# A change to a kernel

A Trainium2 kernel in raw Bass for eight cores. Each change is traced through the code before it is run; then its result is given, and at the end why.

## The inputs

From the reference program:

~~~python
D_MODEL = 1024
BATCH = 8
SEQ = 8192
DEPTH = 1
DEC_BATCH = 32
DEC_SEQ = 2048
PAST_LEN = 128
MIX_WIDTH = D_MODEL
W_A = MIX_WIDTH // 2
W_B = MIX_WIDTH - W_A
HEAD_DIM = 64
N_HEADS_A = W_A // HEAD_DIM
N_HEADS_B = W_B // HEAD_DIM
CONV_A = 3
CONV_B = 31
RMS_EPS = 1e-6
LN_EPS = 1e-5
IN_COLS = 4 * W_A + 3 * W_B
SPLITS = (W_A, 2 * W_A, 3 * W_A, 4 * W_A, 4 * W_A + W_B, 4 * W_A + 2 * W_B)
kernel_name = "hybrid_gated_conv_conformer_encoder"
def setup_inputs(seed: int = 0) -> dict:
    key = jax.random.key(seed)
    ks = jax.random.split(key, 16)
    f32 = jnp.float32
    D = D_MODEL
    x_prompt = jax.random.normal(ks[0], (BATCH, SEQ, D), f32)
    x_sample = jax.random.normal(ks[1], (DEC_BATCH, DEC_SEQ, D), f32)
    c_prompt = jax.random.normal(ks[2], (BATCH, D), f32)
    c_sample = jax.random.normal(ks[3], (DEC_BATCH, D), f32)
    norm_g = 1.0 + 0.02 * jax.random.normal(ks[4], (DEPTH, D), f32)
    w_ada = jax.random.normal(ks[5], (DEPTH, D, 3 * D), f32) * (D ** -0.5)
    b_ada = 0.02 * jax.random.normal(ks[6], (DEPTH, 3 * D), f32)
    w_in = jax.random.normal(ks[7], (DEPTH, D, IN_COLS), f32) * (D ** -0.5)
    conv_a_w = jax.random.normal(ks[8], (DEPTH, CONV_A, W_A), f32) * (CONV_A ** -0.5)
    conv_b_w = jax.random.normal(ks[9], (DEPTH, CONV_B, W_B), f32) * (CONV_B ** -0.5)
    conv_b_b = 0.02 * jax.random.normal(ks[10], (DEPTH, W_B), f32)
    ln_g = 1.0 + 0.02 * jax.random.normal(ks[11], (DEPTH, W_B), f32)
    ln_b = 0.02 * jax.random.normal(ks[12], (DEPTH, W_B), f32)
    w_out = jax.random.normal(ks[13], (DEPTH, MIX_WIDTH, D), f32) * (MIX_WIDTH ** -0.5)
    final_g = 1.0 + 0.02 * jax.random.normal(ks[14], (D,), f32)
    return {"x_prompt": x_prompt, "x_sample": x_sample, "c_prompt": c_prompt, "c_sample": c_sample,
            "norm_g": norm_g, "w_ada": w_ada, "b_ada": b_ada, "w_in": w_in,
            "conv_a_w": conv_a_w, "conv_b_w": conv_b_w, "conv_b_b": conv_b_b,
            "ln_g": ln_g, "ln_b": ln_b, "w_out": w_out, "final_g": final_g}
~~~

## The kernel

This version passes the check below. Parts that the changes do not touch are left out, as marked.

~~~python
import contextlib
import numpy as np
import concourse.bass as bass
import concourse.mybir as mybir
from concourse.bass_utils import run_bass_kernel_spmd
F32 = mybir.dt.float32
BF16 = mybir.dt.bfloat16
AF = mybir.ActivationFunctionType
ALU = mybir.AluOpType
D = 1024
NT = 512
WA_ = 512
INC = 3584
KB = 31
KA = 3
RMS_EPS = 1e-6
LN_EPS = 1e-5
N_CORES = 8
SEQ_TILES = (16, 4, 4, 4, 4)
class Tracker:
    ENGINES = ("tensor", "vector", "scalar", "gpsimd", "sync")
    def __init__(self, nc, stack):
# ... lines 23 to 36 left out
    def _sem(self, key):
        if key not in self.sems:
            self.nsem += 1
            self.sems[key] = self.stack.enter_context(self.nc.semaphore("sm%d" % self.nsem))
            self.count[key] = 0
        return self.sems[key]
    def _need(self, eng, evs):
        need = {}
        for ev in evs:
# ... lines 46 to 50 left out
        for k, v in need.items():
            if self.waited[eng].get(k, 0) >= v:
                continue
            self.waited[eng][k] = v
            sem = self.sems[k]
            self.streams[eng].append(lambda e, sem=sem, v=v: e.wait_ge(sem, v))
    def _deps(self, eng, reads, writes):
        evs = []
        for b in reads:
# ... lines 60 to 64 left out
    def _touch(self, reads, writes):
# ... lines 66 to 68 left out
        for b in writes:
            self.touch[b] = self.clock
    def op(self, eng, fn, reads=(), writes=(), signal=True):
        self._touch(reads, writes)
        self._need(eng, self._deps(eng, reads, writes))
        self.pending[eng].append((tuple(reads), tuple(writes)))
        if signal:
            self.count[eng] += 1
            v = self.count[eng]
            sem = self.sems[eng]
            self.streams[eng].append(lambda e, fn=fn, sem=sem: fn(e).then_inc(sem, 1))
            ev = (eng, v)
            for rs, ws in self.pending[eng]:
                for b in rs:
                    self.readers.setdefault(b, []).append(ev)
                for b in ws:
                    self.lastw[b] = ev
                    self.readers[b] = []
            self.pending[eng] = []
        else:
            self.streams[eng].append(lambda e, fn=fn: fn(e))
    def dma(self, eng, fn, reads=(), writes=(), semkey=None):
        self._touch(reads, writes)
        self._sem(semkey)
        self._need(eng, self._deps(eng, reads, writes))
        self.count[semkey] += 16
        v = self.count[semkey]
        sem = self.sems[semkey]
        self.streams[eng].append(lambda e, fn=fn, sem=sem: fn(e).then_inc(sem, 16))
        ev = (semkey, v)
        for b in reads:
            self.readers.setdefault(b, []).append(ev)
        for b in writes:
            self.lastw[b] = ev
            self.readers[b] = []
        return ev
# ... lines 105 to 110 left out
                def body(e, stream=stream):
                    for f in stream:
                        f(e)
                getattr(block, name)(body)
class Ring:
    def __init__(self, name, bufs, tracker):
        self.name, self.bufs, self.t = name, bufs, tracker
        self.pinned = set()
    def next(self, pin=False):
        cands = [j for j in range(len(self.bufs)) if j not in self.pinned]
        j = min(cands, key=lambda j: self.t.touch.get((self.name, j), -1 + 0.001 * j))
        self.t.clock += 1
        self.t.touch[(self.name, j)] = self.t.clock
        if pin:
            self.pinned.add(j)
        return self.bufs[j], (self.name, j)
    def unpin(self, key):
        self.pinned.discard(key[1])
def build_nc(seq_tiles=SEQ_TILES):
# ... lines 130 to 138 left out
    x_d = nc.dram_tensor("x", [ntiles * NT, D], F32, kind="ExternalInput").ap()
    cT_d = nc.dram_tensor("cT", [D, nseq], F32, kind="ExternalInput").ap()
    ng_d = nc.dram_tensor("ngT", [128, 8], F32, kind="ExternalInput").ap()
    wada_d = nc.dram_tensor("w_ada", [D, 3 * D], F32, kind="ExternalInput").ap()
    bada_d = nc.dram_tensor("b_ada", [1, 3 * D], F32, kind="ExternalInput").ap()
    win_d = nc.dram_tensor("w_in", [D, INC], F32, kind="ExternalInput").ap()
    ca_d = nc.dram_tensor("caT", [128, 4 * KA], F32, kind="ExternalInput").ap()
    wsel_d = nc.dram_tensor("wsel", [128, 4 * 2 * 16], F32, kind="ExternalInput").ap()
    cbb_d = nc.dram_tensor("cbbT", [128, 4], F32, kind="ExternalInput").ap()
    lng_d = nc.dram_tensor("lngT", [128, 4], F32, kind="ExternalInput").ap()
    lnb_d = nc.dram_tensor("lnbT", [128, 4], F32, kind="ExternalInput").ap()
    wout_d = nc.dram_tensor("w_out", [D, D], F32, kind="ExternalInput").ap()
    fg_d = nc.dram_tensor("fg", [1, D], F32, kind="ExternalInput").ap()
    y_d = nc.dram_tensor("y", [ntiles * NT, D], F32, kind="ExternalOutput").ap()
    gate_d = nc.dram_tensor("gate_scratch", [nseq, D], F32).ap()
    with contextlib.ExitStack() as st:
        def sb(name, shape, dt):
            return st.enter_context(nc.sbuf_tensor(name, shape, dt))
        def ps(name, shape, dt):
            return st.enter_context(nc.psum_tensor(name, shape, dt))
        T = Tracker(nc, st)
        w_in_sb = sb("w_in_sb", [128, 8, INC], BF16)
        w_out_sb = sb("w_out_sb", [128, 8, D], BF16)
        WC = sb("WC", [128, 4, 2, 16, 64], BF16)
        Cc2 = sb("Cc2", [128, 64], F32)
        wsel = sb("wsel_sb", [128, 4, 2, 16], F32)
        caH = sb("caH", [128, 4 * KA], F32)
        Bm = sb("Bm", [128, 128], BF16)
        ident = sb("ident", [128, 128], BF16)
        identf = sb("identf", [128, 128], F32)
        Cm = sb("Cm", [128, 128], F32)
        ones = sb("ones", [128, 8], F32)
        mhalf = sb("mhalf", [128, 4], F32)
        cT_sb = sb("cT_sb", [128, 8, nseq], F32)
# ... lines 173 to 175 left out
        caT = sb("caT_sb", [128, 4 * KA], F32)
        cbb = sb("cbb_sb", [128, 4], F32)
        lng = sb("lng_sb", [128, 4], F32)
        lnb = sb("lnb_sb", [128, 4], F32)
        qg = sb("qg", [128, 4], F32)
        qb = sb("qb", [128, 4], F32)
        cbs = sb("cbs", [128, 4], F32)
        gsT = sb("gsT", [128, 8, nseq], F32)
        shT = sb("shT", [128, 8, nseq], F32)
# ... lines 185 to 187 left out
        gb2 = sb("gb2", [128, 2, NT], BF16)
        dmy = sb("dmy", [128, 2], F32)
        hT = sb("hT", [128, 8, NT], BF16)
        yT = sb("yT", [128, 8, NT], BF16)
        u_sb = [sb("u%d" % i, [128, 4, 2, NT + 30], BF16) for i in range(2)]
        t1_sb = [sb("t1%d" % i, [128, 4, NT + 2], BF16) for i in range(2)]
        ga = sb("ga", [128, 4, NT], BF16)
        gb = sb("gb", [128, 4, NT], BF16)
        sqr = Ring("sq", [sb("sq%d" % i, [128, NT], BF16) for i in range(2)], T)
        ssA = sb("ssA", [128, 4], F32)
# ... lines 198 to 202 left out
        XB = Ring("xb", [sb("xb%d" % i, [128, D], F32) for i in range(8)], T)
        TP = Ring("tp", [sb("tp%d" % i, [128, NT], F32) for i in range(5)], T)
        PB = Ring("pb", [ps("pb%d" % i, [128, NT], F32) for i in range(6)], T)
        ptr_t = [ps("ptr%d" % i, [128, 2 * NT], BF16) for i in range(2)]
        PTR = Ring("ptr", [ptr_t[0][:, 0:NT], ptr_t[1][:, 0:NT]], T)
        cur = {"eidx": 0}
        def mk_ident(t, key):
            T.op("gpsimd", lambda e: e.memset(t[:], 0.0), writes=[key])
            T.op("gpsimd", lambda e: e.affine_select(out=t[:], in_=t[:], compare_op=ALU.not_equal, fill=1.0,
                                                     base=0, pattern=[[-1, 128]], channel_multiplier=1),
                 reads=[key], writes=[key])
        wcnt = {"n": 0}
        def load_w_block(kind, blk):
            for kc in range(8):
                load_w_piece(kind, blk, kc)
        def load_w_piece(kind, blk, kc):
            if True:
                stg, skey = TP.next()
# ... lines 221 to 235 left out
        mk_ident(identf, "identf")
        def mk_block(t, key, val, diag=None):
            T.op("gpsimd", lambda e: e.memset(t[:], val), writes=[key])
            T.op("gpsimd", lambda e: e.affine_select(out=t[:, 0:64], in_=t[:, 0:64], compare_op=ALU.is_ge, fill=0.0,
                                                     base=63, pattern=[[0, 64]], channel_multiplier=-1),
                 reads=[key], writes=[key])
            T.op("gpsimd", lambda e: e.affine_select(out=t[:, 64:128], in_=t[:, 64:128], compare_op=ALU.is_ge, fill=0.0,
                                                     base=-64, pattern=[[0, 64]], channel_multiplier=1),
                 reads=[key], writes=[key])
            if diag is not None:
                T.op("gpsimd", lambda e: e.affine_select(out=t[:], in_=t[:], compare_op=ALU.not_equal, fill=diag,
                                                         base=0, pattern=[[-1, 128]], channel_multiplier=1),
                     reads=[key], writes=[key])
        mk_block(Cm, "Cm", -1.0 / 64, diag=63.0 / 64)
        mk_block(Bm, "Bm", 1.0 / 64)
        T.op("gpsimd", lambda e: e.tensor_tensor(out=Cc2[:], in0=Cm[:, 0:64], in1=Cm[:, 64:128], op=ALU.add), reads=["Cm"], writes=["Cc2"])
        for i_ in range(2):
            T.op("gpsimd", lambda e, i_=i_: e.memset(u_sb[i_][:], 0.0), writes=[("u", i_)] + [("us", i_, j_) for j_ in range(4)])
        T.op("gpsimd", lambda e: e.memset(ones[:], 1.0), writes=["ones"])
        T.op("gpsimd", lambda e: e.memset(mhalf[:], -0.5), writes=["mhalf"])
        small = [(cT_sb, cT_d.rearrange("(k p) s -> p k s", p=128), "cT"), (ngT, ng_d, "ngT"), (caT, ca_d, "caT"),
                 (wsel, wsel_d.rearrange("p (j h q) -> p j h q", j=4, h=2), "wsel"), (cbb, cbb_d, "cbb"), (lng, lng_d, "lng"), (lnb, lnb_d, "lnb")]
        for t, d, key in small:
            T.dma("sync", lambda e, t=t, d=d: e.dma_start(out=t[:], in_=d), writes=[key], semkey=("ld", key))
        bstage = [(fg_bc, "fg_bc"), (gate_bc[0], ("gate_bc", 0)), (gate_bc[1], ("gate_bc", 1))]
        for q, (t, key) in enumerate(bstage):
# ... lines 262 to 275 left out
        def a_compute(i):
            for sub in range(4):
                xbuf, xkey = a_prep.bufs[sub]
                T.op("scalar", lambda e, xbuf=xbuf, sub=sub: e.activation(out=xs[:, sub, :], in_=xbuf[:], func=AF.Square,
                                                                          accum_out=ssA[:, sub:sub + 1]),
                     reads=[xkey], writes=[("xs", sub), "ssA"])
            T.op("vector", lambda e: e.tensor_scalar(out=msA[:], in0=ssA[:], scalar1=1.0 / D, scalar2=RMS_EPS, op0=ALU.mult, op1=ALU.add),
                 reads=["ssA"], writes=["msA"])
            T.op("gpsimd", lambda e: e.tensor_tensor(out=rsA[:], in0=msA[:], in1=mhalf[:], op=ALU.pow), reads=["msA", "mhalf"], writes=["rsA"])
            for sub in range(4):
                xbuf, xkey = a_prep.bufs[sub]
                T.op("gpsimd", lambda e, xbuf=xbuf, sub=sub: e.tensor_scalar(out=xs[:, sub, :], in0=xbuf[:], scalar1=rsA[:, sub:sub + 1],
                                                                             scalar2=1.0, op0=ALU.mult, op1=ALU.mult),
                     reads=[xkey, "rsA"], writes=[("xs", sub)])
                XB.unpin(xkey)
        def a_prep(i):
            a_load(i)
            a_compute(i)
# ... lines 294 to 328 left out
        def between():
            for _ in range(2):
                if first_pieces:
                    load_w_piece(*first_pieces.pop(0))
# ... lines 333 to 361 left out
        T.op("tensor", lambda e: e.matmul(bank_cb[:, 0:4], lhsT=Cm[:], rhs=cbb[:], start=True, stop=True),
             reads=["Cm", "cbb"], writes=[bkey_cb])
        T.op("vector", lambda e: e.tensor_copy(out=cbs[:], in_=bank_cb[:, 0:4]), reads=[bkey_cb], writes=["cbs"])
        T.op("vector", lambda e: e.tensor_scalar(out=caH[:], in0=caT[:], scalar1=0.5, scalar2=None, op0=ALU.mult), reads=["caT"], writes=["caH"])
        T.op("vector", lambda e: e.tensor_scalar(out=qg[:], in0=lng[:], scalar1=0.25, scalar2=None, op0=ALU.mult), reads=["lng"], writes=["qg"])
        T.op("vector", lambda e: e.tensor_scalar(out=qb[:], in0=lnb[:], scalar1=0.25, scalar2=None, op0=ALU.mult), reads=["lnb"], writes=["qb"])
        def build_conv_w():
            n_w = 0
            for j in range(4):
                for h in range(2):
                    for q in range(16):
                        eng = "vector" if (n_w % 2 == 0) else "gpsimd"
                        n_w += 1
                        T.op(eng, lambda e, j=j, h=h, q=q: e.tensor_scalar(out=WC[:, j, h, q, :], in0=Cc2[:], scalar1=wsel[:, j, h, q:q + 1],
                                                                           scalar2=0.5, op0=ALU.mult, op1=ALU.mult),
                             reads=["Cc2", "wsel"], writes=[("WC", j, h, q)])
        def load_gate(s):
            g = gate_bc[s % 2]
            T.dma("sync", lambda e, g=g, s=s: e.dma_start(out=g[:], in_=gate_d[s:s + 1, :].partition_broadcast(128)),
                  reads=["gate_d"], writes=[("gate_bc", s % 2)], semkey=("ld_gate", s % 2))
        def a_T(i):
            for kc in range(8):
                a_T_group(i, kc)
        def a_T_group(i, kc):
            s = tile_seq[i]
            if True:
                pt, pkey = PTR.next()
                for sub in range(4):
                    T.op("tensor", lambda e, pt=pt, sub=sub, kc=kc: e.transpose(out=pt[:, sub * 128:(sub + 1) * 128],
                                                                                in_=xs[:, sub, kc * 128:(kc + 1) * 128],
                                                                                identity=ident[:]),
                         reads=[("xs", sub), "ident"], writes=[pkey], signal=(sub == 3))
                if kc % 2 == 0:
                    T.op("scalar", lambda e, pt=pt, kc=kc, s=s: e.activation(out=hT[:, kc, :], in_=pt, func=AF.Identity,
                                                                            scale=gsT[:, kc, s:s + 1], bias=shT[:, kc, s:s + 1]),
                         reads=[pkey, "gsT", "shT"], writes=[("hT", kc)])
                else:
                    T.op("vector", lambda e, pt=pt, kc=kc, s=s: e.tensor_scalar(out=hT[:, kc, :], in0=pt, scalar1=gsT[:, kc, s:s + 1],
                                                                               scalar2=shT[:, kc, s:s + 1], op0=ALU.mult, op1=ALU.add),
                         reads=[pkey, "gsT", "shT"], writes=[("hT", kc)])
        hT_keys = [("hT", kc) for kc in range(8)]
        def mm1(col0):
            bank, bkey = PB.next()
            for kc in range(8):
                T.op("tensor", lambda e, bank=bank, kc=kc: e.matmul(bank[:], lhsT=w_in_sb[:, kc, col0:col0 + 128], rhs=hT[:, kc, :],
                                                                    start=(kc == 0), stop=(kc == 7)),
                     reads=[("w_in", col0 // NT), ("hT", kc)], writes=[bkey], signal=(kc == 7))
            return bank, bkey
        def b1(i):
            slot = i % 2
            u, t1 = u_sb[slot], t1_sb[slot]
            for j in range(4):
                bank, bkey = mm1(2560 + j * 128)
                th, tkey = TP.next()
                T.op("scalar", lambda e, th=th, bank=bank: e.activation(out=th[:], in_=bank[:], func=AF.Tanh, scale=0.5),
                     reads=[bkey], writes=[tkey])
                bank2, bkey2 = mm1(2048 + j * 128)
                for h in range(2):
                    T.op("vector", lambda e, th=th, bank2=bank2, j=j, h=h: e.scalar_tensor_tensor(
                        out=u[64 * h:64 * h + 64, j, h, 15:15 + NT], in0=th[64 * h:64 * h + 64, :], scalar=1.0,
                        in1=bank2[64 * h:64 * h + 64, :], op0=ALU.add, op1=ALU.mult),
                        reads=[tkey, bkey2], writes=[("u", slot)])
            for j in range(4):
                bank, bkey = mm1(0 + j * 128)
                ain, akey = TP.next()
                T.op("scalar", lambda e, ain=ain, bank=bank: e.activation(out=ain[:], in_=bank[:], func=AF.Copy), reads=[bkey], writes=[akey])
                bank2, bkey2 = mm1(1024 + j * 128)
                T.op("vector", lambda e, ain=ain, bank2=bank2, j=j: e.tensor_tensor(out=t1[:, j, 1:1 + NT], in0=bank2[:], in1=ain[:], op=ALU.mult),
                     reads=[akey, bkey2], writes=[("t1", slot)])
            up, t1p = u_sb[1 - slot], t1_sb[1 - slot]
            if tile_first[i]:
                T.op("gpsimd", lambda e: e.memset(u[:, :, :, 0:15], 0.0), writes=[("u", slot)])
                T.op("gpsimd", lambda e: e.memset(t1[:, :, 0:1], 0.0), writes=[("t1", slot)])
            else:
                T.op("gpsimd", lambda e: e.tensor_copy(out=u[:, :, :, 0:15], in_=up[:, :, :, NT:NT + 15]), reads=[("u", 1 - slot)], writes=[("u", slot)])
                T.op("gpsimd", lambda e: e.tensor_copy(out=up[:, :, :, NT + 15:NT + 30], in_=u[:, :, :, 15:30]), reads=[("u", slot)], writes=[("u", 1 - slot)])
                T.op("gpsimd", lambda e: e.tensor_copy(out=t1[:, :, 0:1], in_=t1p[:, :, NT:NT + 1]), reads=[("t1", 1 - slot)], writes=[("t1", slot)])
                T.op("gpsimd", lambda e: e.tensor_copy(out=t1p[:, :, NT + 1:NT + 2], in_=t1[:, :, 1:2]), reads=[("t1", slot)], writes=[("t1", 1 - slot)])
            if tile_last[i]:
                T.op("gpsimd", lambda e: e.memset(u[:, :, :, NT + 15:NT + 30], 0.0), writes=[("u", slot)])
                T.op("gpsimd", lambda e: e.memset(t1[:, :, NT + 1:NT + 2], 0.0), writes=[("t1", slot)])
        def b2_a(j):
            bank, bkey = mm1(1536 + j * 128)
            th, tkey = TP.next()
            T.op("scalar", lambda e, th=th, bank=bank: e.activation(out=th[:], in_=bank[:], func=AF.Tanh, scale=0.5), reads=[bkey], writes=[tkey])
            T.op("vector", lambda e, th=th, bank=bank: e.scalar_tensor_tensor(out=th[:], in0=th[:], scalar=1.0, in1=bank[:], op0=ALU.add, op1=ALU.mult),
                 reads=[tkey, bkey], writes=[tkey])
            bank2, bkey2 = mm1(512 + j * 128)
            T.op("vector", lambda e, th=th, bank2=bank2, j=j: e.tensor_tensor(out=ga[:, j, :], in0=bank2[:], in1=th[:], op=ALU.mult),
                 reads=[tkey, bkey2], writes=[("ga", j)])
        def gbuf(i, j):
            if j < 2 or i % 2 == 0:
                return gb[:, j, :], ("gb", j)
            return gb2[:, j - 2, :], ("gb2", j)
        def b2_b(i, j):
            gdst, gkey = gbuf(i, j)
            bank, bkey = mm1(3072 + j * 128)
            th, tkey = TP.next()
            T.op("scalar", lambda e, th=th, bank=bank: e.activation(out=th[:], in_=bank[:], func=AF.Tanh, scale=0.5), reads=[bkey], writes=[tkey])
            T.op("vector", lambda e, th=th, bank=bank: e.scalar_tensor_tensor(out=gdst, in0=th[:], scalar=1.0, in1=bank[:], op0=ALU.add, op1=ALU.mult),
                 reads=[tkey, bkey], writes=[gkey])
        def conv_a(i, j):
            slot = i % 2
            t1 = t1_sb[slot]
            acc, akey = TP.next()
            T.op("vector", lambda e: e.tensor_scalar(out=acc[:], in0=t1[:, j, 0:NT], scalar1=caH[:, j * KA:j * KA + 1], scalar2=None, op0=ALU.mult),
                 reads=[("t1", slot), "caH"], writes=[akey])
            for k in (1, 2):
                T.op("vector", lambda e, k=k: e.scalar_tensor_tensor(out=acc[:], in0=t1[:, j, k:k + NT], scalar=caH[:, j * KA + k:j * KA + k + 1],
                                                                   in1=acc[:], op0=ALU.mult, op1=ALU.add),
                     reads=[("t1", slot), "caH", akey], writes=[akey])
            T.op("vector", lambda e: e.tensor_tensor(out=yT[:, j, :], in0=acc[:], in1=ga[:, j, :], op=ALU.mult),
                 reads=[akey, ("ga", j)], writes=[("yT", j)])
        def us_dma(i):
            slot = i % 2
            u = u_sb[slot]
            for h in range(2):
                a, b = 64 * h, 64 * (1 - h)
                for j in range(4):
                    T.dma("sync", lambda e, a=a, b=b, h=h, j=j: e.dma_start(out=u[b:b + 64, j, h, 0:NT + 29], in_=u[a:a + 64, j, h, 1:NT + 30]),
                          reads=[("u", slot)], writes=[("us", slot, j)], semkey=("usd", slot, h, j))
        def conv_b(i, j):
            slot = i % 2
            u = u_sb[slot]
            bank, bkey = PB.next()
            for q in range(16):
                for h in range(2):
                    T.op("tensor", lambda e, bank=bank, q=q, h=h: e.matmul(
                        bank[64 * h:64 * h + 64, :], lhsT=WC[:, j, h, q, :], rhs=u[:, j, h, 2 * q:2 * q + NT],
                        start=(q == 0), stop=(q == 15), tile_position=(0, 64 * h)),
                        reads=[("WC", j, h, q), ("u", slot), ("us", slot, j)], writes=[bkey], signal=(q == 15 and h == 1))
            sq, skey = sqr.next()
            T.op("scalar", lambda e, sq=sq, bank=bank: e.activation(out=sq[:], in_=bank[:], func=AF.Square, bias=cbs[:, j:j + 1], scale=1.0),
                 reads=[bkey, "cbs"], writes=[skey])
            cc, ckey = TP.next(pin=True)
            T.op("scalar", lambda e, cc=cc, bank=bank: e.activation(out=cc[:], in_=bank[:], func=AF.Identity, bias=cbs[:, j:j + 1], scale=1.0),
                 reads=[bkey, "cbs"], writes=[ckey])
            return cc, ckey, sq, skey
        def ln_pair(ti, items):
            st_ = []
            for (j, cc, ckey, sq, skey) in items:
                vb, vkey = PB.next()
                T.op("tensor", lambda e, vb=vb, sq=sq: e.matmul(vb[:], lhsT=Bm[:], rhs=sq[:], start=True, stop=True), reads=["Bm", skey], writes=[vkey])
                r, rkey = TP.next(pin=True)
                st_.append((j, cc, ckey, vb, vkey, r, rkey))
            T.op("scalar", lambda e: e.activation(out=dmy[:, 0:1], in_=ones[:, 0:1], func=AF.Ln), reads=["ones"], writes=["dmy0"])
            for (j, cc, ckey, vb, vkey, r, rkey) in st_:
                T.op("scalar", lambda e, r=r, vb=vb: e.activation(out=r[:], in_=vb[:], func=AF.Ln, bias=LN_EPS, scale=1.0), reads=[vkey], writes=[rkey])
                T.op("scalar", lambda e, r=r: e.activation(out=r[:], in_=r[:], func=AF.Exp, scale=-0.5), reads=[rkey], writes=[rkey])
            T.op("scalar", lambda e: e.activation(out=dmy[:, 1:2], in_=ones[:, 0:1], func=AF.Tanh), reads=["ones"], writes=["dmy1"])
            for (j, cc, ckey, vb, vkey, r, rkey) in st_:
                T.op("vector", lambda e, r=r, cc=cc: e.tensor_tensor(out=r[:], in0=cc[:], in1=r[:], op=ALU.mult),
                     reads=[ckey, rkey], writes=[rkey])
                T.op("vector", lambda e, r=r, j=j: e.tensor_scalar(out=r[:], in0=r[:], scalar1=qg[:, j:j + 1], scalar2=qb[:, j:j + 1], op0=ALU.mult, op1=ALU.add),
                     reads=[rkey, "qg", "qb"], writes=[rkey])
            for (j, cc, ckey, vb, vkey, r, rkey) in st_:
                T.op("scalar", lambda e, cc=cc, r=r: e.activation(out=cc[:], in_=r[:], func=AF.Tanh, scale=2.0), reads=[rkey], writes=[ckey])
            for (j, cc, ckey, vb, vkey, r, rkey) in st_:
                T.op("vector", lambda e, cc=cc, r=r: e.scalar_tensor_tensor(out=cc[:], in0=cc[:], scalar=1.0, in1=r[:], op0=ALU.add, op1=ALU.mult),
                     reads=[ckey, rkey], writes=[ckey])
                TP.unpin(rkey)
                gsrc, gkey = gbuf(ti, j)
                T.op("gpsimd", lambda e, cc=cc, j=j, gsrc=gsrc: e.tensor_tensor(out=yT[:, 4 + j, :], in0=cc[:], in1=gsrc, op=ALU.mult),
                     reads=[ckey, gkey], writes=[("yT", 4 + j)])
                TP.unpin(ckey)
        def d_loads(i):
            row0 = i * NT
            for sub in range(4):
                xbuf, xkey = XB.next(pin=True)
                T.dma("sync", lambda e, xbuf=xbuf, r=row0 + sub * 128: e.dma_start(out=xbuf[:], in_=x_d[r:r + 128, :]),
                      writes=[xkey], semkey=("xl", xkey[1]))
                d_loads.bufs[sub] = (xbuf, xkey)
        d_loads.bufs = [None] * 4
        def stage_d(i, nxt=None):
            s = tile_seq[i]
            g = gate_bc[s % 2]
# ... lines 538 to 580 left out
        for i in range(ntiles + 1):
# ... lines 582 to 597 left out
            if prev_ok:
                us_dma(i - 1)
# ... lines 600 to 602 left out
                c0 = (0,) + conv_b(i - 1, 0)
                T.op("scalar", lambda e: e.activation(out=dmy[:, 0:1], in_=ones[:, 0:1], func=AF.Ln), reads=["ones"], writes=["dmy0"])
                c1 = (1,) + conv_b(i - 1, 1)
                conv_a(i - 1, 2)
                conv_a(i - 1, 3)
                ln_pair(i - 1, [c0, c1])
                c2 = (2,) + conv_b(i - 1, 2)
            if cur_ok:
                b2_a(0)
            if prev_ok:
                c3 = (3,) + conv_b(i - 1, 3)
            if cur_ok:
                b2_a(1)
            if prev_ok:
                ln_pair(i - 1, [c2, c3])
            if cur_ok and i + 1 < ntiles:
                a_compute(i + 1)
            if cur_ok:
# ... lines 621 to 634 left out
def _core_inputs(k, x_prompt, x_sample, c_prompt, c_sample, shared):
# ... lines 636 to 639 left out
    m.update(shared)
    return m
def _wsel(w):
    out = np.zeros((128, 4, 2, 16), np.float32)
    p = np.arange(128)
    for j in range(4):
        for h in range(2):
            nat = (p // 64) == h
            for q in range(16):
                out[nat, j, h, q] = w[2 * q, j * 128 + p[nat]]
                if 2 * q + 1 < KB:
                    out[~nat, j, h, q] = w[2 * q + 1, j * 128 + (p[~nat] + 64) % 128]
    return np.ascontiguousarray(out.reshape(128, 128))
def _shared(norm_g, w_ada, b_ada, w_in, conv_a_w, conv_b_w, conv_b_b, ln_g, ln_b, w_out, final_g):
    f = lambda a: np.ascontiguousarray(np.asarray(a, dtype=np.float32))
    return {
        "ngT": f(np.asarray(norm_g)[0].reshape(8, 128).T),
        "w_ada": f(np.asarray(w_ada)[0]),
        "b_ada": f(np.asarray(b_ada)[0].reshape(1, 3 * D)),
        "w_in": f(np.asarray(w_in)[0]),
        "caT": f(np.asarray(conv_a_w)[0].reshape(KA, 4, 128).transpose(2, 1, 0).reshape(128, 4 * KA)),
        "wsel": _wsel(np.asarray(conv_b_w, dtype=np.float32)[0]),
        "cbbT": f(np.asarray(conv_b_b)[0].reshape(4, 128).T),
        "lngT": f(np.asarray(ln_g)[0].reshape(4, 128).T),
        "lnbT": f(np.asarray(ln_b)[0].reshape(4, 128).T),
        "w_out": f(np.asarray(w_out)[0]),
        "fg": f(np.asarray(final_g).reshape(1, D)),
    }
# ... lines 668 to 685 left out
~~~

## The check

Each version is built for the chip and then run in the instruction-level simulator with its race detector on. The run must end, and the outputs must be finite and agree with the reference within bounds. A version can fail by a data race, a semaphore race, a deadlock, NaN or inf, wrong values, a read of memory that it has not written, or a refusal by the build. The simulator fills memory that was never written with NaN and refuses most reads of bytes that still belong to an earlier tile. The race detector takes semaphore waits and drains, with what follows from them, as order. Queue order serves between TensorE's matmuls and transposes, except in the row-tile case below; on another engine it does not order a compute instruction's write after an earlier compute instruction's read, whatever the distance. It also counts as data races, when nothing orders them, two engines on one PSUM bank and 32-partition quadrant, reads included; two matmuls from different row tiles of one tiling mode into one bank and quadrant; and two Pool instructions in which different Q7 cores both read or both write the same 16 partitions, the cores being counted from each operand's start partition. A wait on an engine's compute instruction covers its earlier compute instructions. Most reads of SBUF or PSUM bytes last written under another tensor's name are refused, padding included.

## Change 1, to the kernel above

~~~diff
--- before.py
+++ after.py
@@ -13,6 +13,9 @@
 INC = 3584
 KB = 31
 KA = 3
+NQ = 8
+UW = NT + 32
+XW = NT + 4 * (NQ - 1)
 RMS_EPS = 1e-6
 LN_EPS = 1e-5
 N_CORES = 8
@@ -143,7 +146,7 @@
     bada_d = nc.dram_tensor("b_ada", [1, 3 * D], F32, kind="ExternalInput").ap()
     win_d = nc.dram_tensor("w_in", [D, INC], F32, kind="ExternalInput").ap()
     ca_d = nc.dram_tensor("caT", [128, 4 * KA], F32, kind="ExternalInput").ap()
-    wsel_d = nc.dram_tensor("wsel", [128, 4 * 2 * 16], F32, kind="ExternalInput").ap()
+    wsel_d = nc.dram_tensor("wsel", [128, 4 * 4 * NQ], F32, kind="ExternalInput").ap()
     cbb_d = nc.dram_tensor("cbbT", [128, 4], F32, kind="ExternalInput").ap()
     lng_d = nc.dram_tensor("lngT", [128, 4], F32, kind="ExternalInput").ap()
     lnb_d = nc.dram_tensor("lnbT", [128, 4], F32, kind="ExternalInput").ap()
@@ -159,11 +162,11 @@
         T = Tracker(nc, st)
         w_in_sb = sb("w_in_sb", [128, 8, INC], BF16)
         w_out_sb = sb("w_out_sb", [128, 8, D], BF16)
-        WC = sb("WC", [128, 4, 2, 16, 64], BF16)
-        Cc2 = sb("Cc2", [128, 64], F32)
-        wsel = sb("wsel_sb", [128, 4, 2, 16], F32)
-        caH = sb("caH", [128, 4 * KA], F32)
+        WC = sb("WC", [128, 4, 4, NQ, 32], BF16)
+        dg = sb("dg", [128, 32], F32)
+        wsel = sb("wsel_sb", [128, 4, 4, NQ], F32)
         Bm = sb("Bm", [128, 128], BF16)
+        Bn = sb("Bn", [128, 128], BF16)
         ident = sb("ident", [128, 128], BF16)
         identf = sb("identf", [128, 128], F32)
         Cm = sb("Cm", [128, 128], F32)
@@ -177,8 +180,6 @@
         cbb = sb("cbb_sb", [128, 4], F32)
         lng = sb("lng_sb", [128, 4], F32)
         lnb = sb("lnb_sb", [128, 4], F32)
-        qg = sb("qg", [128, 4], F32)
-        qb = sb("qb", [128, 4], F32)
         cbs = sb("cbs", [128, 4], F32)
         gsT = sb("gsT", [128, 8, nseq], F32)
         shT = sb("shT", [128, 8, nseq], F32)
@@ -189,11 +190,12 @@
         dmy = sb("dmy", [128, 2], F32)
         hT = sb("hT", [128, 8, NT], BF16)
         yT = sb("yT", [128, 8, NT], BF16)
-        u_sb = [sb("u%d" % i, [128, 4, 2, NT + 30], BF16) for i in range(2)]
+        u_sb = [sb("u%d" % i, [128, 4, UW], BF16) for i in range(2)]
+        X = sb("X", [128, 4, 4, XW], BF16)
         t1_sb = [sb("t1%d" % i, [128, 4, NT + 2], BF16) for i in range(2)]
         ga = sb("ga", [128, 4, NT], BF16)
         gb = sb("gb", [128, 4, NT], BF16)
-        sqr = Ring("sq", [sb("sq%d" % i, [128, NT], BF16) for i in range(2)], T)
+        sqr = Ring("sq", [sb("sq%d" % i, [128, NT], BF16) for i in range(4)], T)
         ssA = sb("ssA", [128, 4], F32)
         msA = sb("msA", [128, 4], F32)
         rsA = sb("rsA", [128, 4], F32)
@@ -202,9 +204,7 @@
         rsE = sb("rsE", [128, 8], F32)
         XB = Ring("xb", [sb("xb%d" % i, [128, D], F32) for i in range(8)], T)
         TP = Ring("tp", [sb("tp%d" % i, [128, NT], F32) for i in range(5)], T)
-        PB = Ring("pb", [ps("pb%d" % i, [128, NT], F32) for i in range(6)], T)
-        ptr_t = [ps("ptr%d" % i, [128, 2 * NT], BF16) for i in range(2)]
-        PTR = Ring("ptr", [ptr_t[0][:, 0:NT], ptr_t[1][:, 0:NT]], T)
+        PB = Ring("pb", [ps("pb%d" % i, [128, NT], F32) for i in range(8)], T)
         cur = {"eidx": 0}
         def mk_ident(t, key):
             T.op("gpsimd", lambda e: e.memset(t[:], 0.0), writes=[key])
@@ -248,13 +248,18 @@
                      reads=[key], writes=[key])
         mk_block(Cm, "Cm", -1.0 / 64, diag=63.0 / 64)
         mk_block(Bm, "Bm", 1.0 / 64)
-        T.op("gpsimd", lambda e: e.tensor_tensor(out=Cc2[:], in0=Cm[:, 0:64], in1=Cm[:, 64:128], op=ALU.add), reads=["Cm"], writes=["Cc2"])
+        mk_block(Bn, "Bn", -1.0 / 64)
+        T.op("gpsimd", lambda e: e.memset(dg[:], 0.0), writes=["dg"])
+        for k4 in range(4):
+            T.op("gpsimd", lambda e, k4=k4: e.affine_select(out=dg[:], in_=dg[:], compare_op=ALU.not_equal, fill=0.5,
+                                                            base=-32 * k4, pattern=[[-1, 32]], channel_multiplier=1),
+                 reads=["dg"], writes=["dg"])
         for i_ in range(2):
-            T.op("gpsimd", lambda e, i_=i_: e.memset(u_sb[i_][:], 0.0), writes=[("u", i_)] + [("us", i_, j_) for j_ in range(4)])
+            T.op("gpsimd", lambda e, i_=i_: e.memset(u_sb[i_][:], 0.0), writes=[("u", i_)])
         T.op("gpsimd", lambda e: e.memset(ones[:], 1.0), writes=["ones"])
         T.op("gpsimd", lambda e: e.memset(mhalf[:], -0.5), writes=["mhalf"])
         small = [(cT_sb, cT_d.rearrange("(k p) s -> p k s", p=128), "cT"), (ngT, ng_d, "ngT"), (caT, ca_d, "caT"),
-                 (wsel, wsel_d.rearrange("p (j h q) -> p j h q", j=4, h=2), "wsel"), (cbb, cbb_d, "cbb"), (lng, lng_d, "lng"), (lnb, lnb_d, "lnb")]
+                 (wsel, wsel_d.rearrange("p (j g q) -> p j g q", j=4, g=4), "wsel"), (cbb, cbb_d, "cbb"), (lng, lng_d, "lng"), (lnb, lnb_d, "lnb")]
         for t, d, key in small:
             T.dma("sync", lambda e, t=t, d=d: e.dma_start(out=t[:], in_=d), writes=[key], semkey=("ld", key))
         bstage = [(fg_bc, "fg_bc"), (gate_bc[0], ("gate_bc", 0)), (gate_bc[1], ("gate_bc", 1))]
@@ -362,19 +367,13 @@
         T.op("tensor", lambda e: e.matmul(bank_cb[:, 0:4], lhsT=Cm[:], rhs=cbb[:], start=True, stop=True),
              reads=["Cm", "cbb"], writes=[bkey_cb])
         T.op("vector", lambda e: e.tensor_copy(out=cbs[:], in_=bank_cb[:, 0:4]), reads=[bkey_cb], writes=["cbs"])
-        T.op("vector", lambda e: e.tensor_scalar(out=caH[:], in0=caT[:], scalar1=0.5, scalar2=None, op0=ALU.mult), reads=["caT"], writes=["caH"])
-        T.op("vector", lambda e: e.tensor_scalar(out=qg[:], in0=lng[:], scalar1=0.25, scalar2=None, op0=ALU.mult), reads=["lng"], writes=["qg"])
-        T.op("vector", lambda e: e.tensor_scalar(out=qb[:], in0=lnb[:], scalar1=0.25, scalar2=None, op0=ALU.mult), reads=["lnb"], writes=["qb"])
         def build_conv_w():
-            n_w = 0
             for j in range(4):
-                for h in range(2):
-                    for q in range(16):
-                        eng = "vector" if (n_w % 2 == 0) else "gpsimd"
-                        n_w += 1
-                        T.op(eng, lambda e, j=j, h=h, q=q: e.tensor_scalar(out=WC[:, j, h, q, :], in0=Cc2[:], scalar1=wsel[:, j, h, q:q + 1],
-                                                                           scalar2=0.5, op0=ALU.mult, op1=ALU.mult),
-                             reads=["Cc2", "wsel"], writes=[("WC", j, h, q)])
+                T.op("vector" if j % 2 == 0 else "gpsimd", lambda e, j=j: e.tensor_tensor(
+                    out=WC[:, j].rearrange("p g q c -> p (g q) c"),
+                    in0=wsel[:, j].rearrange("p g q -> p (g q)").unsqueeze(2).to_broadcast([128, 4 * NQ, 32]),
+                    in1=dg[:].unsqueeze(1).to_broadcast([128, 4 * NQ, 32]), op=ALU.mult),
+                     reads=["dg", "wsel"], writes=[("WC", j)])
         def load_gate(s):
             g = gate_bc[s % 2]
             T.dma("sync", lambda e, g=g, s=s: e.dma_start(out=g[:], in_=gate_d[s:s + 1, :].partition_broadcast(128)),
@@ -385,7 +384,8 @@
         def a_T_group(i, kc):
             s = tile_seq[i]
             if True:
-                pt, pkey = PTR.next()
+                bk, pkey = PB.next()
+                pt = bk[:].bitcast(BF16)[:, 0:NT]
                 for sub in range(4):
                     T.op("tensor", lambda e, pt=pt, sub=sub, kc=kc: e.transpose(out=pt[:, sub * 128:(sub + 1) * 128],
                                                                                 in_=xs[:, sub, kc * 128:(kc + 1) * 128],
@@ -416,11 +416,9 @@
                 T.op("scalar", lambda e, th=th, bank=bank: e.activation(out=th[:], in_=bank[:], func=AF.Tanh, scale=0.5),
                      reads=[bkey], writes=[tkey])
                 bank2, bkey2 = mm1(2048 + j * 128)
-                for h in range(2):
-                    T.op("vector", lambda e, th=th, bank2=bank2, j=j, h=h: e.scalar_tensor_tensor(
-                        out=u[64 * h:64 * h + 64, j, h, 15:15 + NT], in0=th[64 * h:64 * h + 64, :], scalar=1.0,
-                        in1=bank2[64 * h:64 * h + 64, :], op0=ALU.add, op1=ALU.mult),
-                        reads=[tkey, bkey2], writes=[("u", slot)])
+                T.op("vector", lambda e, th=th, bank2=bank2, j=j: e.scalar_tensor_tensor(
+                    out=u[:, j, 15:15 + NT], in0=th[:], scalar=1.0, in1=bank2[:], op0=ALU.add, op1=ALU.mult),
+                    reads=[tkey, bkey2], writes=[("u", slot)])
             for j in range(4):
                 bank, bkey = mm1(0 + j * 128)
                 ain, akey = TP.next()
@@ -430,22 +428,20 @@
                      reads=[akey, bkey2], writes=[("t1", slot)])
             up, t1p = u_sb[1 - slot], t1_sb[1 - slot]
             if tile_first[i]:
-                T.op("gpsimd", lambda e: e.memset(u[:, :, :, 0:15], 0.0), writes=[("u", slot)])
+                T.op("gpsimd", lambda e: e.memset(u[:, :, 0:15], 0.0), writes=[("u", slot)])
                 T.op("gpsimd", lambda e: e.memset(t1[:, :, 0:1], 0.0), writes=[("t1", slot)])
             else:
-                T.op("gpsimd", lambda e: e.tensor_copy(out=u[:, :, :, 0:15], in_=up[:, :, :, NT:NT + 15]), reads=[("u", 1 - slot)], writes=[("u", slot)])
-                T.op("gpsimd", lambda e: e.tensor_copy(out=up[:, :, :, NT + 15:NT + 30], in_=u[:, :, :, 15:30]), reads=[("u", slot)], writes=[("u", 1 - slot)])
+                T.op("gpsimd", lambda e: e.tensor_copy(out=u[:, :, 0:15], in_=up[:, :, NT:NT + 15]), reads=[("u", 1 - slot)], writes=[("u", slot)])
+                T.op("gpsimd", lambda e: e.tensor_copy(out=up[:, :, NT + 15:NT + 30], in_=u[:, :, 15:30]), reads=[("u", slot)], writes=[("u", 1 - slot)])
                 T.op("gpsimd", lambda e: e.tensor_copy(out=t1[:, :, 0:1], in_=t1p[:, :, NT:NT + 1]), reads=[("t1", 1 - slot)], writes=[("t1", slot)])
                 T.op("gpsimd", lambda e: e.tensor_copy(out=t1p[:, :, NT + 1:NT + 2], in_=t1[:, :, 1:2]), reads=[("t1", slot)], writes=[("t1", 1 - slot)])
             if tile_last[i]:
-                T.op("gpsimd", lambda e: e.memset(u[:, :, :, NT + 15:NT + 30], 0.0), writes=[("u", slot)])
+                T.op("gpsimd", lambda e: e.memset(u[:, :, NT + 15:NT + 30], 0.0), writes=[("u", slot)])
                 T.op("gpsimd", lambda e: e.memset(t1[:, :, NT + 1:NT + 2], 0.0), writes=[("t1", slot)])
         def b2_a(j):
             bank, bkey = mm1(1536 + j * 128)
             th, tkey = TP.next()
-            T.op("scalar", lambda e, th=th, bank=bank: e.activation(out=th[:], in_=bank[:], func=AF.Tanh, scale=0.5), reads=[bkey], writes=[tkey])
-            T.op("vector", lambda e, th=th, bank=bank: e.scalar_tensor_tensor(out=th[:], in0=th[:], scalar=1.0, in1=bank[:], op0=ALU.add, op1=ALU.mult),
-                 reads=[tkey, bkey], writes=[tkey])
+            T.op("scalar", lambda e, th=th, bank=bank: e.activation(out=th[:], in_=bank[:], func=AF.Silu), reads=[bkey], writes=[tkey])
             bank2, bkey2 = mm1(512 + j * 128)
             T.op("vector", lambda e, th=th, bank2=bank2, j=j: e.tensor_tensor(out=ga[:, j, :], in0=bank2[:], in1=th[:], op=ALU.mult),
                  reads=[tkey, bkey2], writes=[("ga", j)])
@@ -456,74 +452,72 @@
         def b2_b(i, j):
             gdst, gkey = gbuf(i, j)
             bank, bkey = mm1(3072 + j * 128)
-            th, tkey = TP.next()
-            T.op("scalar", lambda e, th=th, bank=bank: e.activation(out=th[:], in_=bank[:], func=AF.Tanh, scale=0.5), reads=[bkey], writes=[tkey])
-            T.op("vector", lambda e, th=th, bank=bank: e.scalar_tensor_tensor(out=gdst, in0=th[:], scalar=1.0, in1=bank[:], op0=ALU.add, op1=ALU.mult),
-                 reads=[tkey, bkey], writes=[gkey])
+            T.op("scalar", lambda e, bank=bank: e.activation(out=gdst, in_=bank[:], func=AF.Silu), reads=[bkey], writes=[gkey])
         def conv_a(i, j):
             slot = i % 2
             t1 = t1_sb[slot]
             acc, akey = TP.next()
-            T.op("vector", lambda e: e.tensor_scalar(out=acc[:], in0=t1[:, j, 0:NT], scalar1=caH[:, j * KA:j * KA + 1], scalar2=None, op0=ALU.mult),
-                 reads=[("t1", slot), "caH"], writes=[akey])
+            T.op("vector", lambda e: e.tensor_scalar(out=acc[:], in0=t1[:, j, 0:NT], scalar1=caT[:, j * KA:j * KA + 1], scalar2=None, op0=ALU.mult),
+                 reads=[("t1", slot), "caT"], writes=[akey])
             for k in (1, 2):
-                T.op("vector", lambda e, k=k: e.scalar_tensor_tensor(out=acc[:], in0=t1[:, j, k:k + NT], scalar=caH[:, j * KA + k:j * KA + k + 1],
+                T.op("vector", lambda e, k=k: e.scalar_tensor_tensor(out=acc[:], in0=t1[:, j, k:k + NT], scalar=caT[:, j * KA + k:j * KA + k + 1],
                                                                    in1=acc[:], op0=ALU.mult, op1=ALU.add),
-                     reads=[("t1", slot), "caH", akey], writes=[akey])
+                     reads=[("t1", slot), "caT", akey], writes=[akey])
             T.op("vector", lambda e: e.tensor_tensor(out=yT[:, j, :], in0=acc[:], in1=ga[:, j, :], op=ALU.mult),
                  reads=[akey, ("ga", j)], writes=[("yT", j)])
-        def us_dma(i):
+        def x_fill(i):
             slot = i % 2
             u = u_sb[slot]
-            for h in range(2):
-                a, b = 64 * h, 64 * (1 - h)
-                for j in range(4):
-                    T.dma("sync", lambda e, a=a, b=b, h=h, j=j: e.dma_start(out=u[b:b + 64, j, h, 0:NT + 29], in_=u[a:a + 64, j, h, 1:NT + 30]),
-                          reads=[("u", slot)], writes=[("us", slot, j)], semkey=("usd", slot, h, j))
-        def conv_b(i, j):
-            slot = i % 2
-            u = u_sb[slot]
-            bank, bkey = PB.next()
-            for q in range(16):
-                for h in range(2):
-                    T.op("tensor", lambda e, bank=bank, q=q, h=h: e.matmul(
-                        bank[64 * h:64 * h + 64, :], lhsT=WC[:, j, h, q, :], rhs=u[:, j, h, 2 * q:2 * q + NT],
-                        start=(q == 0), stop=(q == 15), tile_position=(0, 64 * h)),
-                        reads=[("WC", j, h, q), ("u", slot), ("us", slot, j)], writes=[bkey], signal=(q == 15 and h == 1))
-            sq, skey = sqr.next()
-            T.op("scalar", lambda e, sq=sq, bank=bank: e.activation(out=sq[:], in_=bank[:], func=AF.Square, bias=cbs[:, j:j + 1], scale=1.0),
-                 reads=[bkey, "cbs"], writes=[skey])
-            cc, ckey = TP.next(pin=True)
-            T.op("scalar", lambda e, cc=cc, bank=bank: e.activation(out=cc[:], in_=bank[:], func=AF.Identity, bias=cbs[:, j:j + 1], scale=1.0),
-                 reads=[bkey, "cbs"], writes=[ckey])
-            return cc, ckey, sq, skey
-        def ln_pair(ti, items):
-            st_ = []
-            for (j, cc, ckey, sq, skey) in items:
-                vb, vkey = PB.next()
-                T.op("tensor", lambda e, vb=vb, sq=sq: e.matmul(vb[:], lhsT=Bm[:], rhs=sq[:], start=True, stop=True), reads=["Bm", skey], writes=[vkey])
+            for g in range(4):
+                for k4 in range(4):
+                    T.dma("sync", lambda e, g=g, k4=k4: e.dma_start(out=X[32 * k4:32 * k4 + 32, :, g, :],
+                                                                    in_=u[32 * g:32 * g + 32, :, k4:k4 + XW]),
+                          reads=[("u", slot)], writes=[("X", g, k4)], semkey="xfill")
+        xkeys = [("X", g, k4) for g in range(4) for k4 in range(4)]
+        def conv_b(j):
+            bank, bkey = PB.next(pin=True)
+            for q in range(NQ):
+                for g in range(4):
+                    T.op("tensor", lambda e, q=q, g=g: e.matmul(
+                        bank[32 * g:32 * g + 32, :], lhsT=WC[:, j, g, q, :], rhs=X[:, j, g, 4 * q:4 * q + NT],
+                        start=(q == 0), stop=(q == NQ - 1), tile_position=(0, 32 * g)),
+                        reads=[("WC", j)] + xkeys, writes=[bkey], signal=(q == NQ - 1 and g == 3))
+            zb, zkey = sqr.next()
+            T.op("scalar", lambda e: e.activation(out=zb[:], in_=bank[:], func=AF.Copy), reads=[bkey], writes=[zkey])
+            return {"j": j, "bank": bank, "bkey": bkey, "zb": zb, "zkey": zkey}
+        def ln_center(c):
+            bank, zb = c["bank"], c["zb"]
+            T.op("tensor", lambda e: e.matmul(bank[:], lhsT=Bn[:], rhs=zb[:], start=False, stop=True, skip_group_check=True),
+                 reads=["Bn", c["zkey"]], writes=[c["bkey"]])
+            T.op("scalar", lambda e: e.activation(out=zb[:], in_=bank[:], func=AF.Square, bias=cbs[:, c["j"]:c["j"] + 1], scale=1.0),
+                 reads=[c["bkey"], "cbs"], writes=[c["zkey"]])
+        def ln_var(c):
+            zb = c["zb"]
+            vb, vkey = PB.next(pin=True)
+            T.op("tensor", lambda e: e.matmul(vb[:], lhsT=Bm[:], rhs=zb[:], start=True, stop=True), reads=["Bm", c["zkey"]], writes=[vkey])
+            c["vb"], c["vkey"] = vb, vkey
+        def ln_pair(ti, cs):
+            T.op("scalar", lambda e: e.activation(out=dmy[:, 0:1], in_=ones[:, 0:1], func=AF.Ln), reads=["ones"], writes=["dmy0"])
+            for c in cs:
                 r, rkey = TP.next(pin=True)
-                st_.append((j, cc, ckey, vb, vkey, r, rkey))
-            T.op("scalar", lambda e: e.activation(out=dmy[:, 0:1], in_=ones[:, 0:1], func=AF.Ln), reads=["ones"], writes=["dmy0"])
-            for (j, cc, ckey, vb, vkey, r, rkey) in st_:
-                T.op("scalar", lambda e, r=r, vb=vb: e.activation(out=r[:], in_=vb[:], func=AF.Ln, bias=LN_EPS, scale=1.0), reads=[vkey], writes=[rkey])
+                c["r"], c["rkey"] = r, rkey
+                T.op("scalar", lambda e, r=r, vb=c["vb"]: e.activation(out=r[:], in_=vb[:], func=AF.Ln, bias=LN_EPS, scale=1.0), reads=[c["vkey"]], writes=[rkey])
+                PB.unpin(c["vkey"])
                 T.op("scalar", lambda e, r=r: e.activation(out=r[:], in_=r[:], func=AF.Exp, scale=-0.5), reads=[rkey], writes=[rkey])
-            T.op("scalar", lambda e: e.activation(out=dmy[:, 1:2], in_=ones[:, 0:1], func=AF.Tanh), reads=["ones"], writes=["dmy1"])
-            for (j, cc, ckey, vb, vkey, r, rkey) in st_:
-                T.op("vector", lambda e, r=r, cc=cc: e.tensor_tensor(out=r[:], in0=cc[:], in1=r[:], op=ALU.mult),
-                     reads=[ckey, rkey], writes=[rkey])
-                T.op("vector", lambda e, r=r, j=j: e.tensor_scalar(out=r[:], in0=r[:], scalar1=qg[:, j:j + 1], scalar2=qb[:, j:j + 1], op0=ALU.mult, op1=ALU.add),
-                     reads=[rkey, "qg", "qb"], writes=[rkey])
-            for (j, cc, ckey, vb, vkey, r, rkey) in st_:
-                T.op("scalar", lambda e, cc=cc, r=r: e.activation(out=cc[:], in_=r[:], func=AF.Tanh, scale=2.0), reads=[rkey], writes=[ckey])
-            for (j, cc, ckey, vb, vkey, r, rkey) in st_:
-                T.op("vector", lambda e, cc=cc, r=r: e.scalar_tensor_tensor(out=cc[:], in0=cc[:], scalar=1.0, in1=r[:], op0=ALU.add, op1=ALU.mult),
-                     reads=[ckey, rkey], writes=[ckey])
-                TP.unpin(rkey)
-                gsrc, gkey = gbuf(ti, j)
-                T.op("gpsimd", lambda e, cc=cc, j=j, gsrc=gsrc: e.tensor_tensor(out=yT[:, 4 + j, :], in0=cc[:], in1=gsrc, op=ALU.mult),
-                     reads=[ckey, gkey], writes=[("yT", 4 + j)])
-                TP.unpin(ckey)
+            T.op("scalar", lambda e: e.activation(out=dmy[:, 1:2], in_=ones[:, 0:1], func=AF.Silu), reads=["ones"], writes=["dmy1"])
+            for c in cs:
+                T.op("vector", lambda e, r=c["r"], bank=c["bank"], j=c["j"]: e.scalar_tensor_tensor(
+                    out=r[:], in0=bank[:], scalar=cbs[:, j:j + 1], in1=r[:], op0=ALU.add, op1=ALU.mult),
+                     reads=[c["bkey"], c["rkey"], "cbs"], writes=[c["rkey"]])
+                PB.unpin(c["bkey"])
+            for c in cs:
+                T.op("scalar", lambda e, r=c["r"], j=c["j"]: e.activation(out=r[:], in_=r[:], func=AF.Silu, scale=lng[:, j:j + 1], bias=lnb[:, j:j + 1]),
+                     reads=[c["rkey"], "lng", "lnb"], writes=[c["rkey"]])
+            for c in cs:
+                gsrc, gkey = gbuf(ti, c["j"])
+                T.op("gpsimd", lambda e, r=c["r"], j=c["j"], gsrc=gsrc: e.tensor_tensor(out=yT[:, 4 + j, :], in0=r[:], in1=gsrc, op=ALU.mult),
+                     reads=[c["rkey"], gkey], writes=[("yT", 4 + c["j"])])
+                TP.unpin(c["rkey"])
         def d_loads(i):
             row0 = i * NT
             for sub in range(4):
@@ -596,24 +590,31 @@
                     load_w_block("out", 0)
                     load_w_block("out", 1)
             if prev_ok:
-                us_dma(i - 1)
+                x_fill(i - 1)
                 d_loads(i - 1)
                 conv_a(i - 1, 0)
                 conv_a(i - 1, 1)
-                c0 = (0,) + conv_b(i - 1, 0)
-                T.op("scalar", lambda e: e.activation(out=dmy[:, 0:1], in_=ones[:, 0:1], func=AF.Ln), reads=["ones"], writes=["dmy0"])
-                c1 = (1,) + conv_b(i - 1, 1)
+                c0 = conv_b(0)
+                c1 = conv_b(1)
+                ln_center(c0)
+                c2 = conv_b(2)
+                ln_center(c1)
+                ln_var(c0)
+                c3 = conv_b(3)
+                ln_center(c2)
+                ln_var(c1)
                 conv_a(i - 1, 2)
                 conv_a(i - 1, 3)
                 ln_pair(i - 1, [c0, c1])
-                c2 = (2,) + conv_b(i - 1, 2)
             if cur_ok:
                 b2_a(0)
             if prev_ok:
-                c3 = (3,) + conv_b(i - 1, 3)
+                ln_center(c3)
+                ln_var(c2)
             if cur_ok:
                 b2_a(1)
             if prev_ok:
+                ln_var(c3)
                 ln_pair(i - 1, [c2, c3])
             if cur_ok and i + 1 < ntiles:
                 a_compute(i + 1)
@@ -640,16 +641,13 @@
     m.update(shared)
     return m
 def _wsel(w):
-    out = np.zeros((128, 4, 2, 16), np.float32)
-    p = np.arange(128)
-    for j in range(4):
-        for h in range(2):
-            nat = (p // 64) == h
-            for q in range(16):
-                out[nat, j, h, q] = w[2 * q, j * 128 + p[nat]]
-                if 2 * q + 1 < KB:
-                    out[~nat, j, h, q] = w[2 * q + 1, j * 128 + (p[~nat] + 64) % 128]
-    return np.ascontiguousarray(out.reshape(128, 128))
+    out = np.zeros((4, 32, 4, 4, NQ), np.float32)
+    wk = w.reshape(KB, 4, 4, 32)
+    for q in range(NQ):
+        for k4 in range(4):
+            if 4 * q + k4 < KB:
+                out[k4, :, :, :, q] = wk[4 * q + k4].transpose(2, 0, 1)
+    return np.ascontiguousarray(out.reshape(128, 4 * 4 * NQ))
 def _shared(norm_g, w_ada, b_ada, w_in, conv_a_w, conv_b_w, conv_b_b, ln_g, ln_b, w_out, final_g):
     f = lambda a: np.ascontiguousarray(np.asarray(a, dtype=np.float32))
     return {
~~~

### Trace

1. The diff, in its order.
- Constants `NQ = 8`, `UW = NT + 32 = 544`, `XW = 512 + 28 = 540`. `wsel_d` keeps 128 columns.
- SBUF: `WC` becomes `[128,4,4,8,32]`, `Cc2` becomes `dg [128,32]`, `wsel` is reshaped, and `caH`, `qg`, `qb` go. `Bn` and `X [128,4,4,540]` are new, `u` becomes `[128,4,544]`, and the `sq` ring goes from 2 to 4 buffers.
- PSUM: `PB` goes from 6 to 8 banks and `PTR` goes. `a_T_group` transposes into a BF16 view of a `PB` bank.
- `build_conv_w` uses broadcast `tensor_tensor`. `b1` writes `u` in one operation per j, and the halos lose a dimension.
- `b2_a`, `b2_b` and the LN tail use `AF.Silu`, and `conv_a` uses `caT`.
- `us_dma` becomes `x_fill`, 16 DMAs on one semaphore `"xfill"`. `conv_b` uses four column tiles. `ln_center`, `ln_var` and `ln_pair` are new or rewritten, and the main loop is reordered.
- `_wsel` is rebuilt on the host.

2. Do the new weights meet the right samples? `dg[p,c]` is 0.5 where `p - 32*k4 - c == 0`, so row 32·k4+c holds 0.5 in column c. `x_fill` puts `u[32g+c, j, k4+t]` in `X[32k4+c, j, g, t]`. The matmul for q reads `X[:, j, g, 4q:4q+512]`, so output channel 32g+c sums `w[4q+k4]*u[.., n+4q+k4]`. At q=0 these are taps 0 to 3, at q=3 taps 12 to 15, and at q=7 taps 28 to 31, with tap 31 left zero by `if 4 * q + k4 < KB`. In `_wsel`, `transpose(2, 0, 1)` turns (j,g,c) into (c,j,g), as the assignment needs.

3. Does any read leave written bytes? The q=7 slice is columns 28 to 539 of `X`, within 540. The k4=3 fill reads `u` columns 3 to 542. Columns 0 to 541 are written by data and halos, and column 542 only by the first `memset(u_sb[i_][:], 0.0)`, so it holds 0. It meets tap 31's zero weight and gives 0, not NaN.

4. Scale factors. `u` is 2·GLU and `dg` carries 0.5, so the bank holds the convolution. `ga` was 2·silu against a halved `caH`; now it is silu against `caT`. The B tail was silu/2 times 2·silu; now it is silu times silu. `cbs` stays `Cm`ᵀ·bias, the centred bias. `ln_center` adds -1/64 block sums of a bf16 copy, so the mean is removed with a small rounding. The values agree.

5. Does `start=False` in `ln_center` accumulate? The Trainium skill's PSUM page says `first_mm` clears the bank only on the quadrants written, and any matmul sets the bits of its columns there. The q=0 matmul of each g clears and sets its own quadrant g over 512 columns, so all four quadrants are set when the `Bn` matmul adds. All tiles share row tile 0, so no row-tile conflict arises. ScalarE's Copy read of the bank is in the readers of `bkey`, so PE waits for it.

6. Could VectorE and ScalarE read one bank together in `ln_pair`? VectorE reads `bank` after `rkey`, which follows Exp, Ln of `vb`, the `Bm` matmul, and the Square that was ScalarE's last read of `bank`. That chain is all waits, so the reads are ordered.

7. Pins in `PB`. c0 to c3 hold four banks, `vb` of c0 and c1 two more, leaving two. `ln_pair` frees four. Then c2, c3 and their two `vb` hold four while `b2_a` takes two at a time. The ring does not run dry. `sqr` picks buffers 0, 1, 2, 3 in the first tile and again in later ones, since each is last touched in the order c0 to c3.

8. Is the shared `"xfill"` semaphore ambiguous? A round adds 16·16 = 256. `conv_b` reads all 16 keys, so its wait is for the full total (256, then 512). In round 2 the first DMA depends on the old write of `("X",0,0)`, value 16, which partial increments of several DMAs could meet. `_deps` starts with reads, and `("u", slot)` was last written by the Pool halo copy into `up`. That copy follows the VectorE write of the other `u`, which waited for all 16 readers, value 256. At i=2 and i=15 this closes it.
At i=16 `tile_first` skips that copy. Cover must then come from other waits on sync, such as the stores of `stage_d`, whose lines are left out. For the second DMA of a round the first one's PE wait already covers the total. A residual doubt remains at sequence starts and at i=32.

9. PSUM space: 8 buffers of 2 KiB fill 8 banks, and the `ptr` tensors are gone. The transposes still have BF16 input and output, and both engines may read bf16 there.

10. SBUF space, in bytes per partition, after the change. `w_in_sb` 57344, `w_out_sb` 16384, `WC` 8192, `dg` 128, `wsel` 512, `Bm`+`Bn`+`ident` 768, `identf`+`Cm` 1024, `ones` 32, `mhalf` 16, `cT_sb` 160, `caT` 48, `cbb`+`lng`+`lnb`+`cbs` 64, `gsT`+`shT` 320. Running sum 84992. `gb2` 2048, `dmy` 8, `hT`+`yT` 16384, `u` 2·4352 = 8704, `X` 16·540·2 = 17280, `t1` 2·4112 = 8224, `ga`+`gb` 8192, `sq` 4·1024 = 4096, `ssA` 16, `XB` 32768, `TP` 10240. Running sum 192952.

11. Tensors whose declarations are left out but whose uses are printed. `gate_bc` is two `[128,1024]` buffers filled by a sync DMA from F32 `gate_d`. The Trainium skill's DMA page allows a cast only from GpSimd, so they are F32: 8192. `xs` is `[128,4,1024]`, transposed with the bf16 `ident` into a bf16 output: 8192. `fg_bc` sits in the same staging list as `gate_bc`, and F32 gives 4096. `ngT` is 32, `msA` and `rsA` 32, `rsE` 32. The sum is 192952 + 20576 = 213528, before any other hidden small tensor or padding.

12. Against the limit: the Trainium skill's SBUF page gives 224 KiB active less 16 KiB of descriptor scratch, 208 KiB = 212992. The total is 536 over.
Cross-check on the passing code: the change adds `X` 17280, `sq` 2048 and `Bn` 256, and removes 8192 (`WC`), 8640 (`u`), 128, 48 and 32. Net growth is 2544, so the old total is 210984, inside the limit by 2008. The old kernel fits and the new one does not, on the same count. The one soft term is `fg_bc`: at bf16 the new total would fit.

13. Operands elsewhere: the broadcast `tensor_tensor` has shape `[128,32,32]` on all three sides in SBUF, legal on VectorE and Pool. The `tile_position=(0, 32 * g)` matches output partitions 32g.

14. Weighing. Arithmetic, accumulation bits and pins close. Two doubts remain: the early `xfill` wait at a sequence start, probably covered by unseen sync waits, and the SBUF total, about half a KiB past 208 KiB and met at allocation before anything runs. The forecast is a refusal by the build for lack of SBUF space, resting on `fg_bc` being F32 and on the 208 KiB figure.

Verdict before the run: the build refuses it (chance of passing: 30 in 100).

### Result

The version was refused by the build.

~~~text
AssertionError: ran out of SBUF while allocating tensor tp4 (dt.float32[128, 512]); need 2048B, have 768B (base=228576, top=229344)
  line 673, in kernel: nc = build_nc(SEQ_TILES)
  line 206, in build_nc: TP = Ring("tp", [sb("tp%d" % i, [128, NT], F32) for i in range(5)], T)
  line 159, in sb: return st.enter_context(nc.sbuf_tensor(name, shape, dt))
~~~

## Trying a fix

Step 12 found this fault. Its half KiB was really 1280 bytes: `tp4` needs 2048 and has 768. The fifth `TP` buffer served the four pins of the old `cc` and `r` pairs; `ln_pair` now pins only two `r`, so one buffer can go.

~~~diff
--- before.py
+++ after.py
@@ -204,5 +204,5 @@
         rsE = sb("rsE", [128, 8], F32)
         XB = Ring("xb", [sb("xb%d" % i, [128, D], F32) for i in range(8)], T)
-        TP = Ring("tp", [sb("tp%d" % i, [128, NT], F32) for i in range(5)], T)
+        TP = Ring("tp", [sb("tp%d" % i, [128, NT], F32) for i in range(4)], T)
         PB = Ring("pb", [ps("pb%d" % i, [128, NT], F32) for i in range(8)], T)
         cur = {"eidx": 0}
~~~

The ring now ends at base 228576, below top 229344, so allocation should finish. Printed code pins two of four buffers and holds one more at most, and the tracker orders reuse. Left-out setup or `stage_d` lines may hold more handles unpinned, which would give wrong values. The shared `xfill` semaphore at sequence starts was hidden by the refusal and rests on likely store waits. Both risks are moderate. Chance of passing: 74 in 100.

The patched version passed the check.

The run confirms that four `TP` buffers let every tensor fit and give right values, left-out users included, which the forecast had to guess at; it was not run on a chip. The patch cures the fault and gives up one buffer of rotation, so a staging write may wait earlier for an old user. "The fifth `TP` buffer served the four pins" is false: four pins filled four buffers, and the fifth was spare.

## Why change 1 failed

Every SBUF tensor here is entered on one `ExitStack` and keeps its bytes to the end of the kernel. So the per-partition sizes of all of them must fit together, whichever tensor the allocator reaches last. By shapes alone the change grows that sum by 2544 B. The passing kernel was protected only by about 1264 B left below the top.

On a chip. The build refuses this version, so no program exists and nothing reaches a chip.

The trace in hindsight. Steps 10 to 12 decided it. Every listed size recounts correctly, and the net growth of 2544 holds.

Step 12's "The total is 536 over" is short of the true 1280. Its limit plus 16384 is 229376, where the message's top is 229344. Base 228576 also holds 712 B beyond the listed tensors and 16 KiB. So "inside the limit by 2008" is about 1264.

Step 11's "Tensors whose declarations are left out" is false for `msA`, `rsA` and `rsE`, which the first diff prints.

Step 7's "Then c2, c3 and their two `vb` hold four while `b2_a` takes two at a time" is false. `b2_a(0)` meets two pinned banks and `b2_a(1)` three, for `ln_var(c3)` comes after both calls. The ring still does not run dry.

Step 11's F32 for `fg_bc` rests on a left-out declaration. Step 8 rested on left-out lines too. The refusal says nothing of it, but the patched version passes the check with `x_fill` unchanged.

To carry over. When a change adds a multi-kilobyte SBUF buffer to a nearly full kernel, sum every tensor per partition before and after, and allow several hundred bytes for small tensors and padding that are not listed.
